# A change to a kernel

A Trainium2 kernel in raw Bass. Each change is traced through the code before it is run; then its result is given, and at the end why.

## The inputs

From the reference program:

~~~python
D_MODEL = 1024
BATCH = 1
SEQ = 512
DEPTH = 1
N_MIXERS = 2
HEAD_DIM = 64
MIX_WIDTH = 3 * D_MODEL // 4
MEM_WIDTH = D_MODEL - MIX_WIDTH
MEM_HEADS = 4
MEM_HEAD_DIM = MEM_WIDTH // MEM_HEADS
MEM_TOKENS = 256
RWKV_HEADS = MIX_WIDTH // HEAD_DIM
DECAY_LORA = 64
ICLR_LORA = 64
GATE_LORA = 128
RWKV_COLS = 3 * MIX_WIDTH + DECAY_LORA + ICLR_LORA + GATE_LORA
RWKV_IN = RWKV_COLS + MEM_WIDTH
DIFF_HEADS = MIX_WIDTH // (2 * HEAD_DIM)
DIFF_IN = 3 * MIX_WIDTH + MEM_WIDTH
D_FF = 4 * D_MODEL
N_RWKV_LAYERS = (DEPTH + N_MIXERS - 1) // N_MIXERS
N_DIFF_LAYERS = DEPTH // N_MIXERS
Q_BLOCK = 128
RMS_EPS = 1e-6
GN_EPS = 64e-5
GRID_W = 64
NA_HEADS = 8
NA_KH_MAX = 8
NA_KW = 16
NA_QCB = NA_KW
NA_SPAN = 2 * NA_KW
SW_HEADS = 8
SW_KV_HEADS = 2
SW_WINDOW = 128
SW_BLOCK = 128
T5_BUCKETS = 32
T5_MAX_DIST = 128
FFN_HIDDEN = -(-8 * D_MODEL // (3 * 256)) * 256
A_W = NA_HEADS * HEAD_DIM
B_QW = SW_HEADS * HEAD_DIM
B_KVW = SW_KV_HEADS * HEAD_DIM
IN_WIDTH = sum(IN_WIDTHS)
def setup_inputs(seed=0):
    out = dict(first_inputs(seed))
    for name, value in second_inputs(seed + 1).items():
        if name != "x":
            out[name + "_2"] = value
    return out
def setup_inputs(seed=0):
    import zlib
    import numpy as np
    out = dict(_drawn_inputs(seed))
    spreads = {}
    factors = {'mem_norm_g': 8.0,
     'mem_q_norm_g': 8.0,
     'mem_k_norm_g': 8.0,
     'rw_w2': 5.353,
     'rw_a0': 3.283,
     'rw_k_k': 2.709,
     'rw_lnx_b': 8.0,
     'norm_mix_2': 5.753,
     'q_norm_a_2': 8.0,
     'k_norm_a_2': 8.0,
     'rpb_a_2': 8.0,
     'q_norm_b_2': 8.0,
     'k_norm_b_2': 8.0,
     'sink_b_2': 8.0,
     't5_table_2': 8.0,
     'norm_ffn_2': 8.0}
    for name, (base, spread) in spreads.items():
        noise = np.random.default_rng([zlib.crc32(name.encode()), seed]).standard_normal(out[name].shape)
        drawn = base * np.exp(spread * noise) if base else spread * noise
        out[name] = jnp.asarray(drawn.astype(out[name].dtype))
    for name, factor in factors.items():
        out[name] = (out[name] * factor).astype(out[name].dtype)
    return out
~~~

## The kernel

This version passes the check below. Parts that the changes do not touch are left out, as marked.

~~~python
import itertools
import numpy as np
import concourse.bass as bass
from concourse import mybir
F = mybir.dt.float32
R = mybir.dt.float32r
ALU = mybir.AluOpType
ACT = mybir.ActivationFunctionType
AXX = mybir.AxisListType.X
T = 512
NP = 6
NC = 8
FILL_LAST = 1.0
FILL_PAIR = (1.05, 1.35, 1.35, 1.35, 1.35)
FILL_A, FILL_B = 3, 4.5
SOFT_ROUNDS = 2
LEVELS = (1, 2, 4, 8, 16, 32)
DECAY = 0.6065306597126334
RMS_EPS = 1e-6
GN_EPS = 64e-5
NW = 3
SINGLE = {3: 3, 29: 4}
QUERIES = ("qm", "qa", "qb")
CONSTS = [("bd64", 128), ("mean", 128), ("ident", 128), ("cent", 128),
          ("mneg", 64), ("mpos", 64), ("inclneg", 64), ("inclpos", 64),
          ("level", 64 * 5), ("first", 64), ("firstt", 64), ("same", 64), ("scan", 512), ("rmseps", 1), ("gneps", 1)]
VECS = [("gmem", 8), ("gmix", 8), ("gffn", 8), ("mu", 20), ("w0", 6), ("a0", 6), ("kk", 6),
        ("ka", 6), ("rk", 6), ("lng", 6), ("lnb", 6), ("gmix2", 8), ("gffn2", 8), ("mq", 1),
        ("mk", 1), ("qa", 1), ("ka2", 1), ("qb", 1), ("kb", 1), ("sink", 8)]
def offsets(table):
    at, out = 0, {}
    for name, n in table:
        out[name] = (at, n)
        at += n
    return out, at
C_AT, NCST = offsets(CONSTS)
V_AT, NVEC = offsets(VECS)
NDER = 20 + 6 + 3 + 12 + 8 + 80
A_SPAN, A_KIND = (0, 64, 192, 256), (0, 1, 1, 2)
def b_span(n):
    return max(0, n - 1), min(4, n + 2)
class Plan:
    def __init__(self):
        self.steps, self.totals, self.numbers = [], {}, {}
    def count(self, kind, *key):
        self.totals[kind] = self.totals.get(kind, 0) + 1
        self.numbers[(kind, *key)] = self.totals[kind]
    def step(self, kind, *key):
        self.steps.append((kind, *key))
        self.count(kind, *key)
class Slots:
    def __init__(self, n):
        self.held, self.last, self.i = [False] * n, [None] * n, 0
        self.at, self.before = {}, {}
    def take(self, user):
        k = self.i
        while self.held[k]:
            k = (k + 1) % len(self.held)
            assert k != self.i
        self.i = (k + 1) % len(self.held)
        self.held[k] = True
        self.at[user], self.before[user] = k, self.last[k]
        self.last[k] = user
    def give(self, user):
        self.held[self.at[user]] = False
    def keep(self, k, user):
        assert not self.held[k]
        self.held[k] = True
        self.at[user], self.before[user] = k, self.last[k]
class Tile:
    def __init__(self, kind, key, unit, ver, ks, n, j0, js):
        self.kind, self.key, self.unit, self.ver, self.ks, self.n = kind, key, unit, ver, list(ks), n
        self.cols = [(j0 + (i if js is None else js[i])) * 128 for i in range(len(self.ks))]
class Sets:
    def __init__(self, n, single):
        self.at, self.before, self.nth = [], [], []
        last, uses, turn = {}, {}, 0
        for u in range(n):
            if u in single:
                k = single[u]
            else:
                k, turn = turn % NW, turn + 1
            uses[k] = uses.get(k, 0) + 1
            self.at.append(k)
            self.before.append(last.get(k))
            self.nth.append(uses[k])
            last[k] = u
def run(gen):
    for _ in gen:
        pass
def turns(*gens):
    gens = list(gens)
    while gens:
        for g in list(gens):
            try:
                yield next(g)
            except StopIteration:
                gens.remove(g)
# ... lines 99 to 114 left out
def weave(main, filler, per):
    due = 0.0
    for weight in main:
        due += per * (weight or 1)
        while due >= 1:
            due -= 1
            next(filler, None)
def blend(main, filler, per):
    due = 0.0
    for room in main:
        due += per * room
        while due > 0:
            took = next(filler, None)
            if took is None:
                break
            due -= took
# ... lines 131 to 134 left out
def spaced(gen, took):
    for _ in gen:
        yield took
def make_plan(units):
    plan = Plan()
    step, count = plan.step, plan.count
# ... lines 141 to 147 left out
    state = {"loads": 0, "splits": 0, "units": 0, "lo": "wlo", "ahead": 1, "held": None}
# ... lines 149 to 153 left out
    def loads(n):
        while state["loads"] < n:
            step("load", state["loads"])
            state["loads"] += 1
    def splits(n, more=True):
        while state["splits"] < min(n, len(units)):
            u = state["splits"]
            if more:
                loads(min(u + NW, len(units)))
            plan.numbers[("lo", u)] = state["lo"]
            step("split", u)
            count(state["lo"], u)
            state["splits"] += 1
    def unit(name):
        u = state["units"]
        assert units[u][0] == name, (units[u][0], name)
        state["units"] += 1
        splits(u + state["ahead"])
# ... lines 172 to 182 left out
    def tile(kind, key, name, ver, ks, n=T, j0=0, keep=None, hold=None, js=None, last=True,
             own=False):
# ... lines 185 to 188 left out
        plan.tiles.append(Tile(kind, key, u, ver, ks, n, j0, js))
# ... lines 190 to 192 left out
        if own:
            M.take(("own", t))
# ... lines 195 to 215 left out
        elif kind == "res" and key[0] is not None:
# ... lines 217 to 222 left out
        if own:
            M.give(("own", t))
        if kind in ("wa", "gd", "slab"):
            if state["held"] is None:
                shift(t)
            else:
                state["held"].append(t)
# ... lines 230 to 261 left out
        if kind == "res" and key[0] is not None:
# ... lines 263 to 273 left out
    def around(g1, g2, mid):
# ... lines 275 to 279 left out
        run(mid)
        run(g1)
        run(g2)
# ... lines 283 to 285 left out
    firsts = [tile(kind, key, ("rw", m), "x", range(8), own=kind == "slab")
# ... lines 287 to 320 left out
    run(first_norm)
    state["held"] = held = []
    for n, g in enumerate(firsts):
        run(g)
# ... lines 325 to 328 left out
    state["held"] = None
    state["ahead"] = NW
    def mem_projections():
        for i in range(2):
            k = tile("km", (i,), ("memk", i), "mem", range(8), n=256)
            yield from itertools.islice(k, 5)
            run(mem_rows)
            yield from k
# ... lines 337 to 350 left out
    def mem_attention():
        def item(n):
# ... lines 353 to 360 left out
            yield from rounds(SOFT_ROUNDS)
# ... lines 362 to 371 left out
        yield from pipeline([item(n) for n in range(8)])
    def projection(p, i):
        state["held"] = held = []
        yield from couples(tile("slab", (p, i), ("rw", 6 * i + p), "x", range(8)))
        state["held"] = None
# ... lines 377 to 389 left out
    def bonus(p):
        step("bo", p)
        ftmp.give(("sq", p))
        yield 1.0
    def ahead(p):
# ... lines 395 to 397 left out
        yield from rates(p)
        yield from k
# ... lines 400 to 408 left out
        yield from r
# ... lines 410 to 416 left out
        yield from v
    def inverse(p):
        two("xm", p)
        yield 1.4
        two("sb", p)
        yield 0.9
        two("na", p)
        yield 0.7
        for kind in ("nb", "vn", "kn"):
            bank(kind, p)
            yield 0.7
        two("sk", p)
        step("ai", p)
        yield 1.0
        for l in range(1, len(LEVELS)):
            if l == 3:
                two("gv", p)
                yield 0.7
            two("t1", p, l)
            if l > 1:
                two("xt", p, l - 1)
            yield 1.6
            if l < len(LEVELS) - 1:
                two("xu", p, l)
                yield 1.4
        bank("yu", p)
        yield 1.2
    def states(p, room=0.2):
        two("uw", p)
        yield 1.0
        two("pd", p)
        yield 0.5
        two("phi", p)
        yield 0.6
        two("yo1", p)
        yield 0.6
        for ch in range(1, NC - 1):
            step("st", p, ch)
            yield room
        bank("yo2", p)
        yield 0.9
    def tail(p):
        step("gsq", p)
        yield 0
        bank("root", "t", p)
        yield 0.9
        yield 0
        bank("tn", p)
        yield 0.5
        yield 0
        bank("tg", p)
        yield 1.0
        step("tlo", p)
        count("Ulo", "mix", p)
        yield 0
    def values_and_queries():
        yield from projection(0, 2)
        for i in range(2):
            yield from couples(tile("qm", (i,), ("rw", 20 + i), "x", range(8)))
    mem_rows = norm(("m",))
    def between():
        square(0)
        yield
        yield
        run(rates(0))
        yield
        yield
        decays(0)
        yield
        for j in range(2):
            step("row", "m", j)
        yield
        step("exps", 0)
        step("kf", 0)
        yield
        yield
        bank("root", "f", 0)
        yield
        next(mem_rows)
        yield
        yield
        bank("kk", 0)
        yield
    filler = between()
    weave(spaced(values_and_queries(), 1), filler, 1)
    run(filler)
    run(mem_projections())
    flush()
    flush()
    state["ahead"] = NW - 1
    state["lo"] = "wlo_pool"
    mem_att = mem_attention()
    mix_order = (0, 1, 2, 3, 4, 6, 7, 5)
    for p in range(NP - 1):
        gens = [itertools.chain(bonus(p), *((states(p - 1), tail(p - 1)) if p else ())), ahead(p + 1)]
# ... lines 512 to 531 stand in the diff
        if ahead_of:
            around(gens.pop(0), gens.pop(0), ahead_of.pop())
        for g in gens:
            run(g)
    for c in range(4):
        tiles(tile("ff1", (c, i), ("f1", 8 * c + i), "gffn", range(8)) for i in range(8))
        for i in range(8):
            run(tile("res", ("gmix2" if c == 3 else None, i), ("f2", c, i), ("glu1", c), range(8)))
    ahead_of.append(norm(("n", "gmix2")))
    tiles(tile("qa", (i,), ("wi", i), "gmix2", range(8)) for i in range(4))
    for i in range(4):
        run(tile("ka", (i,), ("wi", 4 + i), "gmix2", range(8)))
    for j in range(4):
        M.take(("va", j))
    for u in range(4):
        w = unit(("va", u))
        plan.unit_end[w] = ("va", u)
        step("va", u, w)
    step("vaout")
    for j in range(4):
        M.give(("va", j))
    for i in range(4):
        run(tile("qb", (i,), ("wi", 12 + i), "gmix2", range(8)))
    run(tile("kb", (), ("wi", 16), "gmix2", range(8)))
    run(tile("vb", (), ("wi", 17), "gmix2", range(8)))
    def attention(ab):
        left = [4] * 4
        def item(hp, j):
            n = 16 * ab + 4 * hp + j
            for i in range(2):
                M.take(("as", n, i))
            step("as", n)
            for i in range(2):
                M.give(("as", n, i))
            yield
            step("an", n)
            if ab == 0 and hp < 3 and j != 1:
                step("bias", 0, hp + 1, A_KIND[j])
            elif ab == 0 and hp == 3 and j >= 2:
                step("bias", 1, j - 2, 0)
            elif ab and j == 3 and hp < 2:
                step("bias", 1, hp + 2, 0)
            yield from rounds(SOFT_ROUNDS)
            for i in range(ab + 1):
                M.take(("at", n, i))
            step("at", n)
            for i in range(ab + 1):
                M.give(("at", n, i))
            yield
            step("av", n)
            left[hp] -= 1
            if not left[hp]:
                step("ahi", 4 * ab + hp)
                yield
                yield
                step("alo", 4 * ab + hp)
                count("Ulo", "att", 4 * ab + hp)
            yield
        yield from pipeline([item(hp, j) for hp in range(4) for j in range(4)])
    def some_gates(ids):
        for i in ids:
            yield from tile("g", (i,), ("wi", 18 + i), "gmix2", range(8))
    for kind in range(3):
        step("bias", 0, 0, kind)
    M.keep(4, ("odd",))
    state["lo"] = "wlo_pool"
    filler = some_gates(range(8))
    weave(attention(0), filler, FILL_A)
    run(filler)
    def branch_a():
        for m in range(4):
            hold = []
            yield from tile("ga", (2 * m,), ("ba", m), "att", range(4), hold=hold, last=False)
            yield from tile("ga", (2 * m + 1,), ("ba", m), "att", range(4), j0=4, keep=hold[0])
    def side_b():
        yield from some_gates(range(8, 10))
        yield from branch_a()
        yield from some_gates(range(10, 16))
    filler = side_b()
    weave(attention(1), filler, FILL_B)
    run(filler)
    flush()
    flush()
    for m in range(4):
        hold = []
        run(tile("both", (2 * m,), ("bb", m), "att", range(4, 8), hold=hold, last=False))
        run(tile("both", (2 * m + 1,), ("bb", m), "att", range(4, 8), j0=4, keep=hold[0]))
    state["lo"] = "wlo"
    for i in range(8):
        run(tile("res", ("gffn2", i), ("wo2", i), "y2", range(8)))
    ahead_of.append(norm(("n", "gffn2")))
    for c, n in enumerate((8, 8, 6)):
        tiles(tile(kind, (c, i), (w, 8 * c + i), "gffn2", range(8)) for i in range(n)
              for w, kind in (("fg", "gate"), ("fu", "up")))
        for i in range(8):
            run(tile("last" if c == 2 else "res", (None, i), ("fd", c, i), ("glu", c), range(n)))
            if c == 2:
                step("out", i)
    assert state["units"] == len(units)
# ... lines 631 to 652 left out
def block_program(nc, xT, memT, wts, vecs, cst, w2a2, g2, biasA, biasB, xN, memN, out, units):
# ... lines 654 to 675 left out
    Wraw = [sb(f"Wraw{i}", [128, 1024]) for i in range(NW)]
    Wsp = [(sb(f"Whi{i}", [128, 1024], R), sb(f"Wlo{i}", [128, 1024], R)) for i in range(NW)]
# ... lines 678 to 689 left out
    bonus3 = [sb(f"bonus{i}", [128, T]) for i in range(3)]
# ... lines 691 to 767 left out
    def acts(ver):
        if ver == "mem":
            return memHhi, memHlo
        if ver in ("mix", "att", "gffn2") or ver[0] == "glu1":
# ... lines 772 to 775 left out
    S = {n: nc.alloc_semaphore("s_" + n) for n in (
# ... lines 777 to 784 left out
        "bk x0 y0 ai zsq bonus mmax mrec pn hkb amax aexp arec an sqr gated gact gsig sig act resq "
# ... lines 786 to 790 left out
    def bank_of(t):
        return MB[plan.M.at["own", t]] if ("own", t) in plan.M.at else D[t % 2]
    def out_of(user):
# ... lines 794 to 807 left out
        if kind == "own":
# ... lines 809 to 838 left out
    def tensor_program(e):
# ... lines 840 to 851 left out
        def written(ver, k):
            if ver == "mem":
                w.wait_ge(S["mlo"], N("mlo", "mem", k))
            elif ver == "mix" and k >= 6:
                w.wait_ge(S["umem"], N("mpv_lo", k - 6))
            elif ver in ("mix", "att", "gffn2") or ver[0] == "glu1":
# ... lines 858 to 860 left out
        def d_free(t):
            if ("own", t) in plan.M.at:
                bank("own", t)
                return
            before = [x for x in range(t % 2, t, 2) if ("own", x) not in plan.M.at]
# ... lines 866 to 960 left out
        def bonus(p):
            w.wait_ge(S["rk"], N("kk", p))
            if p >= 2:
                w.wait_ge(S["st_out"], N("st", p - 2, NC - 2))
            mm(OB[:], c("bd64"), ftmp[plan.F.at["sq", p]][:], True, True).then_inc(S["bo"])
# ... lines 966 to 1096 left out
        def state_step(p, ch):
# ... lines 1098 to 1100 left out
            if ch == 1:
                if p:
                    w.wait_ge(S["st_out"], N("st", p - 1, NC - 2))
                w.wait_ge(S["bo_out"], min(p + 2, NP))
# ... lines 1105 to 1208 left out
        steps = {"mm": weight_block, "vmm": vm_block, "va": va_block, "root": root, "rs": norm_rows,
                 "hn": head_rows, "kk": key_rows, "tn": group_rows, "sg": decay, "ta": rate, "bo": bonus,
# ... lines 1211 to 1234 left out
        before = plan.F.before[user]
# ... lines 1236 to 1244 left out
        before = ring.before[user]
# ... lines 1246 to 1275 left out
    own = {}
    def number(kind, key):
        own[kind] = own.get(kind, 0) + 1
        plan.numbers[(kind, *key)] = own[kind]
# ... lines 1280 to 1284 left out
    for s in plan.steps:
# ... lines 1286 to 1292 left out
        if x.kind == "res" and x.key[0] is not None:
            number("sqr", x.key)
            if x.key[1]:
                number("sqr_add", x.key)
                sq_adds[x.key[0]] = own["sqr_add"]
# ... lines 1298 to 1305 left out
    def rs_of(t):
# ... lines 1307 to 1311 left out
        return RSb, ("n", "gmix2" if x.ver == "gmix2" else "gffn" if x.ver == "gffn" else "gffn2")
    def vector_program(e):
        w = Waits(e)
        turn = [0]
        def own(instruction):
# ... lines 1317 to 1348 left out
        def root(kind, *key):
# ... lines 1350 to 1360 left out
            if kind == "f":
                own(e.tensor_scalar(x, x, 1e-12, None, ALU.max))
# ... lines 1363 to 1367 left out
            own(e.reciprocal(x, x))
# ... lines 1369 to 1380 left out
        def evict(t):
# ... lines 1382 to 1403 left out
            elif x.kind in ("res", "last"):
# ... lines 1405 to 1408 left out
                if x.ver == "mix":
# ... lines 1410 to 1416 left out
            elif x.kind == "ff1":
                z = tmp_of(("raw", t))
                tmp_free(w, ("raw", t))
                norm_ready(w, ("n", "gffn"))
# ... lines 1421 to 1486 left out
        def bonus(p):
            w.wait_ge(S["bo"], p + 1)
            w.wait_ge(S["shift"], N("shift", slab_tile[p, 2]))
            if p >= 3:
                w.wait_ge(S["bonus"], p - 2)
            e.scalar_tensor_tensor(bonus3[p % 3][:], OB[:], 64.0, v_[:], ALU.mult, ALU.mult).then_inc(S["bo_out"])
# ... lines 1493 to 1588 left out
        def group_rows(p):
# ... lines 1590 to 1594 left out
            e.scalar_tensor_tensor(y2, y2, v("lnb", p), bonus3[p % 3][:], ALU.add, ALU.add).then_inc(S["bonus"])
        def gate_rows(p):
            w.wait_ge(S["tg"], p + 1)
            w.wait_ge(S["bonus"], p + 1)
# ... lines 1599 to 1615 left out
        def mem_scores(n):
# ... lines 1617 to 1621 left out
            own(p)
# ... lines 1623 to 1631 left out
        def mem_turn(n):
            w.wait_ge(S["mt"], n + 1)
            w.wait_ge(S["mv"], n - 1)
            if n < 2:
                w.wait_ge(S["bk"], NP)
                w.wait_ge(S["bt"], 2 * NP)
# ... lines 1638 to 1642 left out
        def scores(n):
# ... lines 1644 to 1663 left out
            own(e.tensor_reduce(x[:, 0:2], s[:, 0:2 * width].rearrange("p (h x) -> p h x", h=2), AXX, ALU.max))
# ... lines 1665 to 1667 left out
            else:
                h = 2 * hp
                own(e.scalar_tensor_tensor(x[:, 2:4], x[:, 0:2], -1.0, nsink[:, h:h + 2], ALU.mult, ALU.min))
                own_ready()
                e.tensor_tensor(x[:, 6:8], x[:, 2:4], vec("sink")[:, h:h + 2], ALU.add).then_inc(S["amax"])
        def weights(n):
            x = st[n % 4]
            w.wait_ge(S["aexp"], n + 1)
            if n >= 16:
                own(e.tensor_tensor(x[:, 4:6], x[:, 4:6], x[:, 6:8], ALU.add))
# ... lines 1678 to 1705 left out
        steps = {"split": split, "x": token, "mx": mem_token, "root": root, "rs": norm_rows, "evict": evict,
                 "shift": shift, "cum": cumulate, "kk": key_rows, "bo": bonus, "ops": operands, "xm": first_scores, "sb": score_b,
# ... lines 1708 to 1717 left out
    def va_parts(j):
        outs = [(va[j][:], 0, 128)]
        if j < 3:
            outs.append((vs[j][0:64, :], 64, 128))
        if j:
            outs.append((vs[j - 1][64:128, :], 0, 64))
        return outs
    def scalar_program(e):
        w = Waits(e)
        def split(u):
# ... lines 1728 to 1731 left out
            if k == 4:
                w.wait_ge(S["yo1"], NP - 1)
                w.wait_ge(S["phi"], NP - 1)
# ... lines 1735 to 1774 left out
        def evict(t):
            x = tiles[t]
            n = x.n
            if x.kind in ("ga", "last", "vb") or x.kind == "res" and x.key[0] is None:
# ... lines 1779 to 1800 left out
            elif x.kind == "res":
# ... lines 1802 to 1828 left out
        def gained(ver, i):
# ... lines 1830 to 1838 left out
            else:
                to = accb
                if ver != "gffn":
                    w.wait_ge(S["spread_out"], N("spread", "rs", "n", {"gmix2": "gffn", "gffn2": "gmix2"}[ver]))
# ... lines 1843 to 1882 left out
            def step(p):
                w.wait_ge(S[kind], p + 1)
                if p == 0:
                    mem_done(w)
                if p >= 2:
                    w.wait_ge(S[last], p - 1)
                e.activation(to(p % 2), stk(MB[plan.M.at[kind, p]]), ACT.Copy, scale=scale).then_inc(S[kind + "_out"])
            return step
        def by_heads(kind, to, n, last=None):
            def step(p, *l):
                w.wait_ge(S[kind], N(kind, p, *l))
                if last and p >= 2:
                    w.wait_ge(S[last], p - 1)
                if p == 0 and kind == "na":
                    mem_done(w)
                for h in range(2):
                    b = MB[plan.M.at[(kind, p, *l, h)]]
                    e.copy(of_head(to(p % 2), h)[:, :, n], blocks(b[:, 0:4 * (n.stop - n.start)],
                                                                   n.stop - n.start)).then_inc(S[kind + "_out"])
            return step
        def outputs_within(p):
            w.wait_ge(S["yo1"], p + 1)
            if p:
                w.wait_ge(S["Ulo"], N("Ulo", "mix", p - 1))
# ... lines 1907 to 1915 left out
        def mem_scores(n):
# ... lines 1917 to 1921 left out
            if n < 3:
                w.wait_ge(S["ar"], 2 * NP)
                w.wait_ge(S["rk"], N("kk", NP - 1))
                w.wait_ge(S["bt"], 2 * NP)
# ... lines 1926 to 2001 left out
    def pool_program(e):
        w = Waits(e)
        before = [None]
# ... lines 2005 to 2022 left out
        def evict(t):
            x = tiles[t]
            if x.kind == "res" and x.key[0] is not None and x.key[1]:
# ... lines 2026 to 2093 left out
    def sync_program(e):
        w = Waits(e)
        def load(u):
# ... lines 2097 to 2099 left out
            if k == 4:
                w.wait_ge(S["yo2"], NP - 1)
# ... lines 2102 to 2119 left out
        def residual_in():
            w.wait_ge(S["tile"], tile_n[slab_tile[NP - 1, 2]])
# ... lines 2122 to 2139 left out
        steps = {"load": load, "xload": token, "rowload": rows_in, "cload": constants_in, "memload": mem_in, "gateload": gates_in,
                 "Xload": residual_in,
# ... lines 2142 to 2163 left out
def unit_list():
    u = [(("rw", m), 1024) for m in (18, 19, 6, 0, 12, 20, 21)]
    u += [(("memk", i), 1024) for i in range(2)] + [(("memv", i), 1024) for i in range(2)]
    u += [(("rw", 6 * i + p), 1024) for p in range(1, NP) for i in (1, 0, 2)]
    u += [(("wo", i), 1024) for i in range(8)]
# ... lines 2169 to 2211 left out
def kernel(**inputs):
    import concourse.bacc as _bacc
    from concourse.bass_utils import run_bass_kernel_spmd as _run
# ... lines 2215 to 2221 left out
    def unit(name):
# ... lines 2223 to 2230 left out
        if kind == "wo":
# ... lines 2232 to 2257 left out
    vec = {"gmem": cols(a["mem_norm_g"]), "gmix": cols(a["norm_mix_g"]), "gffn": cols(a["norm_ffn_g"]),
# ... lines 2259 to 2297 left out
~~~

## The check

Each version is built for the chip and then run in the instruction-level simulator with its race detector on. The run must end, and the outputs must be finite and agree with the reference within bounds. A version can fail by a data race, a semaphore race, a deadlock, NaN or inf, wrong values, a read of memory that it has not written, or a refusal by the build. The simulator fills memory that was never written with NaN and refuses most reads of bytes that still belong to an earlier tile. The race detector takes semaphore waits and drains, with what follows from them, as order. Queue order serves between TensorE's matmuls and transposes, except in the row-tile case below; on another engine it does not order a compute instruction's write after an earlier compute instruction's read, whatever the distance. It also counts as data races, when nothing orders them, two engines on one PSUM bank and 32-partition quadrant, reads included; two matmuls from different row tiles of one tiling mode into one bank and quadrant; and two Pool instructions in which different Q7 cores both read or both write the same 16 partitions, the cores being counted from each operand's start partition. A wait on an engine's compute instruction covers its earlier compute instructions. Most reads of SBUF or PSUM bytes last written under another tensor's name are refused, padding included.

## Change 1, to the kernel above

~~~diff
--- before.py
+++ after.py
@@ -512,20 +512,25 @@
         filler = turns(*gens)
         blend(inverse(p), filler, FILL_PAIR[p])
         run(filler)
-    outs = [tile("res", ("gffn", i), ("wo", i), "mix", mix_order, js=mix_order, own=i == 2) for i in range(3)]
+    outs = [tile("res", ("gffn", i), ("wo", i), "mix", mix_order, js=mix_order, own=i >= 2) for i in range(4)]
+    def early_blocks():
+        for g in outs[:2]:
+            yield from spaced(itertools.islice(g, 4), 0.8)
+    filler = turns(itertools.chain(bonus(NP - 1), states(NP - 2), tail(NP - 2)), mem_att, early_blocks())
+    blend(inverse(NP - 1), filler, FILL_PAIR[-1])
+    run(filler)
+    step("Xload")
     def beside():
-        yield from turns(itertools.chain(bonus(NP - 1), states(NP - 2), tail(NP - 2)), mem_att)
-        step("Xload")
         for i, g in enumerate(outs):
-            state["ahead"] = (NW - 1, NW, NW - 1)[i]
-            yield from spaced(itertools.islice(g, 7), 0.8)
-        state["ahead"] = NW - 1
+            state["ahead"] = min(NW - 1, NW + 1 - i)
+            yield from spaced(itertools.islice(g, 3 if i < 2 else 7), 0.8)
+        state["ahead"] = NW
     filler = beside()
     blend(itertools.chain(inverse(NP - 1), states(NP - 1, 0.6), spaced(tail(NP - 1), 1)), filler, FILL_LAST)
     run(filler)
     state["lo"] = "wlo"
     for i in range(8):
-        run(outs[i] if i < 3 else tile("res", ("gffn", i), ("wo", i), "mix", range(8), own=i == 3))
+        run(outs[i] if i < 4 else tile("res", ("gffn", i), ("wo", i), "mix", range(8)))
     ahead_of = [norm(("n", "gffn"))]
     def tiles(gens):
         gens = list(gens)
~~~

### Trace

1. The diff, in order. Hunk line 1: `outs` grows from three to four tiles, and `own=i >= 2` gives tiles 2 and 3 a bank of the `M` ring, as before. Lines 2-4: `early_blocks` takes four blocks of `outs[0]` and of `outs[1]`. Lines 5-7: a new `filler` of bonus(5), states(4), tail(4), `mem_att` and the early blocks, and a new `blend(inverse(NP - 1), filler, FILL_PAIR[-1])`. Line 8: `step("Xload")` moves out of `beside`. `beside` now takes 3 or 7 blocks and sets `state["ahead"]`. The final loop now makes only tiles 4 to 7 freshly, with no own bank. The context line `blend(itertools.chain(inverse(NP - 1), states(NP - 1, 0.6), ...` is left as it was.

2. Order of weight units. `tile` yields, so its body runs at the first `next`. `early_blocks` starts `outs[0]`, then `outs[1]`. The unit list has 7 + 4 + 15 = 26 entries before `wo`, so these are units 26 and 27, and `assert units[u][0] == name` holds. `beside` continues both (3 more blocks each), then starts 28 and 29. Each generator gets 4 + 3 = 7 blocks, as before. Order is kept.

3. Do the early blocks read `mix` rows not yet made? `mix_order` begins 0, 1, 2, 3. `tail(p)` counts `Ulo` for p; tails 0 to 3 were run in the loop p = 1..4, before this hunk. Block 4 comes from tail(4), and 6 and 7 from `mem_att`; all of these are emptied by `run(filler)` before `beside` begins. `written` waits on the named counts. That suspicion is closed by `run(filler)`.

4. Weight sets. `SINGLE = {3: 3, 29: 4}`; unit 29 is `("wo", 3)`, in set 4. Its load has `w.wait_ge(S["yo2"], NP - 1)` and its split waits on `yo1` and `phi` at 5: the counts of states(0..4). With ahead = 2 at unit 26, `splits(28)` reaches split 27 and `loads(30)`, so load 29 may stand on the sync queue while states(4) is still running. TensorE needs nothing from the later loads to finish states(4), since units 26, 27 and 28 are loaded ahead of 29. The values of ahead are then min(2, 4 - i) = 2, 2, 2, 1. Split 29 comes with unit 28 (`splits(30)`), after states(4). No cycle here.

5. `FILL_PAIR[-1]`: five entries, so 1.35. `Xload` waits on `S["tile"]` for pair 5's value slab, which is done in the loop at p = 4. The further lines of `residual_in` are left out. Evictions of `res` tiles that read the residual come at the ends of the tiles, after `Xload`. Nothing found on the printed lines.

6. How many times does pair 5's inverse enter the plan? In the old text `inverse(NP - 1)` appeared once, in the last `blend`. The new text has `blend(inverse(NP - 1), filler, FILL_PAIR[-1])` and then, unremoved, `blend(itertools.chain(inverse(NP - 1), states(NP - 1, 0.6), ...`. `inverse` is a generator function with no guard, so each call makes a fresh generator and steps `xm`, `sb`, `na`, `nb`, `vn`, `kn`, `sk`, `ai`, `t1`, `xt`, `xu`, `gv`, `yu` all over again with p = 5. So the plan holds it twice.

7. What does a repeated key do to the plan? `count` does `self.totals[kind] + 1` and then `self.numbers[(kind, *key)] = self.totals[kind]`. With `ai` as the example, one step per p: pairs 0 to 4 give 1 to 5, the first inverse(5) gives 6, the second gives 7, and `numbers[("ai", 5)]` ends at 7. `Slots.take` likewise overwrites `at[user]` and `before[user]`. The engine programs run over `plan.steps` after the plan is complete, so both executions see only the second's number, slot and predecessor.

8. Follow this into the scalar program. `by_heads` serves `na` (`if p == 0 and kind == "na"`): `w.wait_ge(S[kind], N(kind, p, *l))`. At the first execution for p = 5 the count named is the second execution's. TensorE's first `na` raises the semaphore only to its own, lower count. So ScalarE stands still in its in-order stream until TensorE issues the second `na`, a whole inverse later.

9. Can TensorE get that far without ScalarE? Between the two come the first inverse's remaining steps, states(4), tail(4) and eight items of memory attention. `outputs_within`, `mem_scores` and the copies made by `by_heads` all stand in the scalar program and behind the stuck wait. The exponentials of `mem_attention` cannot come either, and `mem_turn` on VectorE is paced by `mt` and `mv`. TensorE's own waits on these outputs are left out, but banks of `M` are few and reused, and the transposes and products need the evicted operands. TensorE therefore stops before the second `na`, and each waits for the other.

10. There is a second route, even earlier. The first `xm` of pair 5 uses `plan.M.at` and `before` of the second `xm`. The slot's predecessor at the second take is a user taken between the two, such as a late `t1`, `xt` or `yu` of the first inverse, or memory attention. A wait for that user's eviction stands ahead of the instruction that makes it, on the same TensorE queue. The exact wait lines are left out, so step 8's printed wait carries the finding.

11. Could the plan itself refuse? `take` asserts only that a free slot exists; `keep(4, ("odd",))` shows at least five slots, and two own banks plus a pair make four. `step` has no check for a repeated key. `assert state["units"] == len(units)` holds, since `inverse` uses no units. So building the plan goes through.

12. Could a race or wrong value be met before the stall? The first `xm` or `sb` may land in a bank belonging to the second take. A conflict there is possible, but it needs the ring wait to be passed, which step 10 makes unlikely. Engine streams run independently and meet only at semaphores, as the Trainium skill says in its big-picture page, so nothing else releases the ScalarE wait.

13. Weighing. The new tiles, early blocks and unit 29 trace clean. The doubled `inverse(NP - 1)` gives waits for counts that only later instructions produce. The forecast is a deadlock in the first inverse of pair 5; a bank conflict ahead of it ranks second.

Verdict before the run: it deadlocks (chance of passing: 3 in 100).

### Result

The version deadlocked.

~~~text
DeadlockException: Deadlock detected!
simulate(): machine quiescent with 7 timeline(s) still parked — deadlock:
  Core 0: DVE waits for PE, PE waits for DVE.
  Core 0: DVE is stuck at I-3811 (TensorTensor, kernel.py:1511): s_xm (Sem147) is 5 and must be >= 6. PE I-8943 (Matmult, kernel.py:847) would add 1, but comes 16 instructions after I-8927, where PE is stuck; 1 more instruction would add to it.
  Core 0: PE is stuck at I-8927 (EventSemaphore, just before kernel.py:847): s_t1_out (Sem188) is 50 and must be >= 69. DVE I-3871 (TensorTensor, kernel.py:1556) would add 1, but comes 41 instructions after I-3811, where DVE is stuck; 19 more instructions would add to it.
  Core 0: PL is stuck at I-891 (EventSemaphore, just before kernel.py:2078): s_xm_out (Sem181) is 10 and must be >= 12. DVE I-3811 (TensorTensor, kernel.py:1511) would add 1, but DVE is stuck at it; 3 more instructions would add to it.
  Core 0: ACT is stuck at I-1710 (EventSemaphore, just before kernel.py:1932): s_mmax (Sem237) is 0 and must be >= 1. DVE I-3821 (TensorScalarPtr, kernel.py:1631) would add 1, but comes 7 instructions after I-3811, where DVE is stuck; 7 more instructions would add to it.
  Core 0: SP is stuck at I-247 (DMACopy, kernel.py:2108): s_yo2 (Sem164) is 4 and must be >= 5. PE I-9469 (Matmult, kernel.py:847) would add 1, but comes 489 instructions after I-8927, where PE is stuck; 1 more instruction would add to it.
~~~

## Trying a fix

Step 6 found the doubled `inverse(NP - 1)`, and step 10 the route that struck. PE, before pair 5's first `xm`, needs `s_t1_out` at 69, but five inverses gave 50 and a sixth ends at 60. DVE therefore sees `s_xm` at 5, not 6. The final `blend` must drop its inverse.

~~~diff
--- before.py
+++ after.py
@@ -527,5 +527,5 @@
         state["ahead"] = NW
     filler = beside()
-    blend(itertools.chain(inverse(NP - 1), states(NP - 1, 0.6), spaced(tail(NP - 1), 1)), filler, FILL_LAST)
+    blend(itertools.chain(states(NP - 1, 0.6), spaced(tail(NP - 1), 1)), filler, FILL_LAST)
     run(filler)
     state["lo"] = "wlo"
~~~

Each pair now has one inverse, so every key of pair 5 again names one count, slot and predecessor. Its states follow the inverse in the new `blend`. Weight units 26 to 29 keep their order, and load 29 waits only for states(4). Two own banks beside a pair need four `M` slots. The remaining risk is a left-out wait that leaned on `Xload` standing before the weight loads, or on the old placing of output tile 3. A pass is likely. Chance of passing: 81 in 100.

The patched version passed the check.

The run confirms that dropping the repeated inverse ends the deadlock in the simulator; the patched version was not run on a chip. The patch cures the fault and keeps the early blocks and both own banks, giving up nothing. No printed line repeats the slip. In "Its states follow the inverse in the new `blend`", only the inverse stands in the new `blend`; the states come after it, in the later one. "load 29 waits only for states(4)" guesses past left-out lines 2097 to 2099.

## Why change 1 failed

The deciding rule is the code's own: a step key whose count or slot the engine programs wait on may enter the plan only once, because `count` and `take` keep one record per key and the engine programs read it after the plan is complete. Nothing checks this. Before the change, the single call of `inverse(NP - 1)` protected these lines. A chip would hang too: the engines synchronize only through semaphores, as the Trainium skill's big-picture page says. Not run there.

The trace in hindsight. The forecast was right. Step 6 decided it, and step 7 gave the overwritten numbers. Step 10's route is the reported one: a bank's predecessor whose count comes later, though its ring lines were left out and `t1` was only one of its examples.

Step 8 is false in "ScalarE stands still in its in-order stream until TensorE issues the second `na`": ACT parks at `s_mmax`, behind DVE. Step 10's "step 8's printed wait carries the finding" fails for the same reason: PE waits on `s_t1_out`.

Step 9's stop on TensorE rested on left-out waits; the result confirms only that stop, at the first `xm`. Its "each waits for the other", said of TensorE and ScalarE, is false: the cycle is PE with DVE, and ACT only waits for DVE. Its placing of all of ScalarE's memory attention "behind the stuck wait" is false too: PE had not issued any `na` of pair 5, so ACT's `s_mmax` wait stands ahead of its first `na` wait for that pair. The second-ranked bank conflict of steps 12 and 13 was not met; the patched version takes each key of that inverse once and passes.

To carry over. When a change moves a generator's steps to a new place in a plan whose counts and slots are keyed by step, check that the old call is gone: a second run of the same keys overwrites the numbers and slot records that the first run waits on.
